# A change to a kernel

A Trainium2 kernel in raw Bass. Each change is traced through the code before it is run; then its result is given, and at the end why.

## The inputs

From the reference program:

~~~python
D_MODEL = 1024
BATCH = 1
SEQ = 256
DEPTH = 2
PLE_DIM = 256
EPS = 1e-6
N_ATTN_HEADS = 8
N_BUCKETS = 32
MAX_DISTANCE = 128
SC_WIDTH = D_MODEL // 2
CONV_WIDTH = 3
SWA_HEADS = N_ATTN_HEADS
SWA_KV_HEADS = 2
SWA_HEAD_DIM = (D_MODEL // 2) // SWA_HEADS
SWA_WINDOW = 128
SWA_BLOCK = 128
SWA_Q_WIDTH = SWA_HEADS * SWA_HEAD_DIM
SWA_KV_WIDTH = SWA_KV_HEADS * SWA_HEAD_DIM
D_IN_EVEN = 3 * SC_WIDTH + SWA_Q_WIDTH + 2 * SWA_KV_WIDTH
MOBA_HEADS = N_ATTN_HEADS
MOBA_HEAD_DIM = D_MODEL // MOBA_HEADS
MOBA_BLOCK = 256
MOBA_TOPK = 3
MOBA_Q_CHUNK = 32
D_FF = ((8 * D_MODEL // 3 + 127) // 128) * 128
N_EXPERTS = 8
TOP_K = 2
D_FF_EXPERT = 7 * D_MODEL // 2
N_EVEN = (DEPTH + 1) // 2
N_ODD = DEPTH // 2
kernel_name = "hybrid_conv_swa_moba_moe_trunk"
_drawn_inputs = setup_inputs
def setup_inputs(seed: int = 0) -> dict:
    key = jax.random.key(seed)
    ks = iter(jax.random.split(key, 40))
    f32 = jnp.float32
    def dense(shape, fan_in):
        return jax.random.normal(next(ks), shape, f32) * (fan_in ** -0.5)
    def gain(shape):
        return 1.0 + 0.05 * jax.random.normal(next(ks), shape, f32)
    return {
        "x": jax.random.normal(next(ks), (BATCH, SEQ, D_MODEL), f32),
        "p": jax.random.normal(next(ks), (DEPTH, BATCH, SEQ, PLE_DIM), f32),
        "rel_bias": 0.5 * jax.random.normal(next(ks), (N_BUCKETS, N_ATTN_HEADS), f32),
        "final_norm": gain((D_MODEL,)),
        "e_norm_mix": gain((N_EVEN, D_MODEL)),
        "e_w_in": dense((N_EVEN, D_MODEL, D_IN_EVEN), D_MODEL),
        "e_conv_w": dense((N_EVEN, CONV_WIDTH, SC_WIDTH), CONV_WIDTH),
        "e_sinks": 0.5 * jax.random.normal(next(ks), (N_EVEN, SWA_HEADS), f32),
        "e_w_out": dense((N_EVEN, SC_WIDTH + SWA_Q_WIDTH, D_MODEL), SC_WIDTH + SWA_Q_WIDTH),
        "e_norm_ffn": gain((N_EVEN, D_MODEL)),
        "e_ffn_gate": dense((N_EVEN, D_MODEL, D_FF), D_MODEL),
        "e_ffn_up": dense((N_EVEN, D_MODEL, D_FF), D_MODEL),
        "e_ffn_down": dense((N_EVEN, D_FF, D_MODEL), D_FF),
        "e_norm_ple": gain((N_EVEN, D_MODEL)),
        "e_ple_gate": dense((N_EVEN, D_MODEL, D_MODEL), D_MODEL),
        "e_ple_proj": dense((N_EVEN, PLE_DIM, D_MODEL), PLE_DIM),
        "o_norm_mix": gain((N_ODD, D_MODEL)),
        "o_w_qkv": dense((N_ODD, D_MODEL, 3 * D_MODEL), D_MODEL),
        "o_w_o": dense((N_ODD, D_MODEL, D_MODEL), D_MODEL),
        "o_norm_ffn": gain((N_ODD, D_MODEL)),
        "o_router": dense((N_ODD, D_MODEL, N_EXPERTS), D_MODEL),
        "o_exp_gate": dense((N_ODD, N_EXPERTS, D_MODEL, D_FF_EXPERT), D_MODEL),
        "o_exp_up": dense((N_ODD, N_EXPERTS, D_MODEL, D_FF_EXPERT), D_MODEL),
        "o_exp_down": dense((N_ODD, N_EXPERTS, D_FF_EXPERT, D_MODEL), D_FF_EXPERT),
        "o_norm_ple": gain((N_ODD, D_MODEL)),
        "o_ple_gate": dense((N_ODD, D_MODEL, D_MODEL), D_MODEL),
        "o_ple_proj": dense((N_ODD, PLE_DIM, D_MODEL), PLE_DIM),
    }
def setup_inputs(seed=0):
    import zlib
    import numpy as np
    out = dict(_drawn_inputs(seed))
    spreads = {}
    factors = {'e_sinks': 4.742, 'o_norm_ple': 66.872, 'e_norm_ple': 3.262, 'o_norm_mix': 2.96}
    for name, (base, spread) in spreads.items():
        noise = np.random.default_rng([zlib.crc32(name.encode()), seed]).standard_normal(out[name].shape)
        drawn = base * np.exp(spread * noise) if base else spread * noise
        out[name] = jnp.asarray(drawn.astype(out[name].dtype))
    for name, factor in factors.items():
        out[name] = (out[name] * factor).astype(out[name].dtype)
    return out
~~~

## The kernel

This version passes the check below. Parts that the changes do not touch are left out, as marked.

~~~python
from contextlib import ExitStack
import numpy as np
import concourse.bass as bass
from concourse import mybir
F32 = mybir.dt.float32
F32R = mybir.dt.float32r
I32 = mybir.dt.int32
U32 = mybir.dt.uint32
ALU = mybir.AluOpType
ACT = mybir.ActivationFunctionType
AX = mybir.AxisListType.X
P = 128
SEQ, D, HEADS, BUCKETS, PLE = 256, 1024, 8, 32, 256
TT = SEQ // P
KC = D // P
EPS = 1e-6
HALF = 512
MASKED = -1e30
DIAGS = 3 * P
# ... lines 20 to 26 left out
CUT = 7 * P
UP = 2 * CUT
BLOCKS = D_FFE // UP
PARTS = CUT // P
# ... lines 31 to 33 left out
SMALL = P // 2
# ... lines 35 to 39 left out
TILE = 2048
RAW, HI, LO = 6, 4, 3
# ... lines 42 to 47 left out
PROJ1_T = OUT1_T + 4
MOE_T = PROJ1_T + 1
RING = (2, 3, 4, 5, 0, 1, 6, 7)
STEP_TILES = 48
SKIP = 8
DUO_TILES = STEP_TILES * BLOCKS
# ... lines 54 to 59 stand in the diff
CYCLE = 12
assert all(CYCLE % n == 0 for n in (RAW, HI, LO)) and STEP_TILES % len(RING) == 0 and STEP_WIDE % CYCLE == 0
assert all((MOE_T + i) % RAW == RING[i] for i in range(RAW))
C_IDENT, C_TRI, C_IOTA, C_ONES = 0, P, 2 * P, 3 * P
C_BEFORE = 4 * P
C_EIDX = C_BEFORE + EXPERTS * EXPERTS
# ... lines 66 to 91 left out
def trunk(nc, x, p, rel_bias, final_norm, e_norm_mix, e_w_in, e_conv_w, e_sinks, e_w_out,
# ... lines 93 to 101 left out
    with ExitStack() as ctx:
        def sb(name, shape, dt=F32):
            return ctx.enter_context(nc.sbuf_tensor(name, shape, dt))
        def sem(name):
            return ctx.enter_context(nc.semaphore(name))
        raw = sb("raw", [P, RAW, TILE])
        w_hi = sb("w_hi", [P, HI, TILE], F32R)
        w_lo = sb("w_lo", [P, LO, TILE], F32R)
        h = sb("h", [P, TT, D])
        xn = sb("xn", [P, TT, D])
        x_hi = sb("x_hi", [P, KC, SEQ], F32R)
# ... lines 113 to 120 stand in the diff
        ring = [raw[:, i] for i in range(RAW)] + [raw_6[:, :], raw_7[:, :]]
        r_raw = sb("r_raw", [P, KC, EXPERTS])
        r_hl = sb("r_hl", [P, KC, 2, EXPERTS], F32R)
        r_hi, r_lo = r_hl[:, :, 0], r_hl[:, :, 1]
        zeros_r = sb("zeros_r", [P, P], F32R)
        gainT = sb("gainT", [P, KC, 6])
        q_scale = sb("q_scale", [P, TT])
# ... lines 128 to 139 stand in the diff
        work = sb("work", [P, 6 * D])
        gain_rows = work[0:6, 0:D]
        rdiag = score[:, 0, 0:SEQ]
        hg = work[:, 4 * D:6 * D].rearrange("p (t n) -> p t n", t=TT)
        gated_up = work[:, 2 * HALF:3 * HALF]
        proj1 = bias[:, 0:6].rearrange("p h m -> p (h m)")[:, 0:2 * D].rearrange("p (b n) -> p b n", b=4)
        oh = work[0:BUCKETS + 1, 4224:4992]
        taps = work[0:3 * SC // P, 4992:5120]
        p_raw = work[:, 5 * D:6 * D].rearrange("p (l t n) -> p l t n", l=2, t=TT)
# ... lines 149 to 155 left out
        conv_a = work[:, 3712:4224].rearrange("p (j t) -> p j t", j=2)
        q1T = work[:, 0:2 * D].rearrange("p (j t) -> p j t", j=HEADS)
        k1T = work[:, 2 * D:4 * D].rearrange("p (j t) -> p j t", j=HEADS)
        v1 = work[:, 4 * D:6 * D].rearrange("p (t n) -> p t n", t=TT)
        hid = work[:, 0:UP]
        sig = work[:, 2 * D:4 * D].rearrange("p (b n) -> p b n", b=4)
        xg_sb = work[:, 4 * D:5 * D]
        zero_rows = work[:, 4 * D:5 * D]
# ... lines 164 to 176 stand in the diff
        gain = bias.rearrange("p h m -> p (h m)")[:, 2 * D:3 * D]
        route = work[:, 4 * D:5 * D]
        logitT = work[0:2 * EXPERTS, 5 * D:5 * D + SEQ]
        ffn_silu = work[:, 0:D].rearrange("p (t n) -> p t n", t=TT)
        ffn_hid = work[:, D:2 * D].rearrange("p (t n) -> p t n", t=TT)
        ffn_hi = [m_hi[:, 4 * i:4 * i + 4] for i in range(2)]
        ffn_lo = [m_lo[:, 4 * i:4 * i + 4] for i in range(2)]
        jobs = sb("jobs", [P, EXTRA + 1, 2, 2, TT])
# ... lines 185 to 195 left out
        R = lambda a, n: route[:, a:a + n]
# ... lines 197 to 206 left out
        before = cst[:, C_BEFORE:C_EIDX].rearrange("p (e f) -> p e f", e=E)
# ... lines 208 to 231 left out
        is_small = R(984, 8)
        banks = [ctx.enter_context(nc.psum_tensor(f"banks{i}", [P, 2 * HALF], F32)) for i in range(4)]
        bank = [banks[i // 2][:, i % 2 * HALF:(i % 2 + 1) * HALF] for i in range(8)]
        in_halves = lambda a: a.rearrange("p (f n) -> p f n", f=2)
# ... lines 236 to 242 stand in the diff
        gain_rows_loaded, gain_loaded = sem("gain_rows_loaded"), sem("gain_loaded")
        gainT_ready, gainT_made = sem("gainT_ready"), sem("gainT_made")
        rstd_made, rdiag_made = sem("rstd_made"), sem("rdiag_made")
        rrow_ready, rrow_made, rows_scaled = sem("rrow_ready"), sem("rrow_made"), sem("rows_scaled")
# ... lines 247 to 254 left out
        xT_ready, x_hi_made, x_lo_made = sem("xT_ready"), sem("x_hi_made"), sem("x_lo_made")
# ... lines 256 to 260 left out
        scores_ready, negmax_ready, exp_made = sem("scores_ready"), sem("negmax_ready"), sem("exp_made")
        probs_ready, probT_ready, probT_made = sem("probs_ready"), sem("probT_ready"), sem("probT_made")
        oT_ready, oT_hi_made, oT_lo_made = sem("oT_ready"), sem("oT_hi_made"), sem("oT_lo_made")
# ... lines 264 to 294 left out
        def tile_at(i, j=None, b=None):
            n = MOE_T - SKIP + i
            if j is not None:
                n = n + DUO_TILES * j
            return n if b is None else n + STEP_TILES * b
        def wide_tiles(j=None):
            return OPEN_WIDE if j is None else WIDE_AT
        def wide_no(w, j=None, b=None):
            n = MOE_T + w
            if j is not None:
                n = n + STEP_WIDE * BLOCKS * j
# ... lines 306 to 315 stand in the diff
                r = r + (STEP_TILES // len(RING)) * b
            return tile_loaded[slot], 16 * r + 16
        def chunk_of(q, c0=0):
            first = c0 + q // 2 * 2 * P
            return slice(first + q % 2, first + 2 * P, 2) if q < PARTS - 1 else slice(first, first + P)
# ... lines 321 to 338 left out
        TURN_BANKS = {0: (4, 5, 6, 7), 1: (4, 5, 6, 7), 2: (4, 6, 5, 7), 3: (4, 6, 5, 7), 4: (4, 5, 6, 7), 5: (2, 3, 0, 1)}
        def wait_sum(eng, done, b, n):
            eng.wait_ge(*((tile_used, n + 1) if b == 3 else (sum_ready, 3 * done + (b if done == 4 else BANKS.index(b)) + 1)))
        @block.sync
        def _(sp):
            def load(n, src):
                if n >= RAW:
                    sp.wait_ge(lo_made, n - RAW + 1)
                place_tile(n % RAW, src)
            def place_tile(slot, src):
                sp.dma_start(ring[slot][:, 0:src.shape[1] * src.shape[2]].rearrange("p (c n) -> p c n", c=src.shape[1]), src)\
                  .then_inc(tile_loaded[slot], 16)
            def cols_of(w, c0, n, k0=0, k=KC):
                return w[k0 * P:(k0 + k) * P, c0:c0 + n].rearrange("(c p) n -> p c n", p=P)
            def rows_of(w, pair):
                return w[pair * 2 * P:(pair + 1) * 2 * P, :].rearrange("(c p) n -> p c n", p=P)
            for t in range(TT):
                sp.dma_start(h[:, t], x[0, t * P:(t + 1) * P, :]).then_inc(x_loaded[t], 16)
# ... lines 357 to 386 left out
            for i in range(4):
                load(OUT1_T + i, rows_of(o_w_o[0], i))
            load(PROJ1_T, rows_of(o_ple_proj[0], 0))
            eg = o_exp_gate[0].rearrange("e (c p) (b n) -> e b p c n", p=P, n=UP)
            eu = o_exp_up[0].rearrange("e (c p) (b n) -> e b p c n", p=P, n=UP)
            by_block = o_exp_down[0].rearrange("e (b r) n -> e b r n", r=CUT)
            ed = by_block[:, :, 0:(PARTS - 1) * P].rearrange("e b (i p c) n -> e b i p c n", p=P, c=2)
# ... lines 394 to 399 stand in the diff
                    elif i - SKIP == RAW:
                        sp.wait_ge(logitT_ready, 1)
# ... lines 402 to 408 stand in the diff
                else:
# ... lines 410 to 416 stand in the diff
            def down(e, of, ks, at, j, b):
                for k in ks:
                    block = BLOCKS * of + k // 4
                    load_part(ed[e, block, k % 4] if k % 4 < 3 else ed_last[e, block], at + k - ks[0], j, b)
            def second_part(wide, small, of, j, b):
                down(wide, of, range(4), 32, j, b)
                up(eu, small, of, 36, j, b)
                down(wide, of, range(4, 8), 44, j, b)
            def superstep(wide, of, small_was, of_was, small, j, b):
                up(eg, wide, of, 0, j, b)
                down(small_was, of_was, range(8), 8, j, b)
                up(eu, wide, of, 16, j, b)
                up(eg, small, of, 24, j, b)
                second_part(wide, small, of, j, b)
            def wide_of(j):
# ... lines 432 to 446 stand in the diff
                else:
                    k = OPEN_GATE.index(i)
                    load_part(eg[first_small, 0, :, k:k + 1], i, None, None)
            second_part(0, first_small, 0, None, None)
            def pair(j):
                wide, small = wide_of(j), small_of(j)
                superstep(wide, 1, small, 0, small, j, 1)
                sp.wait_ge(jobs_ready, 1)
# ... lines 455 to 458 left out
            last = last_duo(sp)
            with sp.Fori(DUOS - 2, last) as j:
                pair(j)
            wide, small = wide_of(last), small_of(last)
            superstep(wide, 1, small, 0, small, last, 1)
            for k in range(8):
# ... lines 465 to 471 stand in the diff
                sp.wait_ge(late_out if t else early_out, half + 1)
                sp.dma_start(out[0, t * P:(t + 1) * P, cols], xn[:, t, cols]).then_inc(out_stored, 16)
            sp.wait_ge(out_stored, 16 * 4)
        @block.gpsimd
        def _(pool):
            def load_bias(layer):
                for col, n in ((0, 2 * P), (2 * P, P)):
                    pool.dma_start(bias[:, :, col:col + n],
                                   bass.AP(tensor=diag_dram.tensor, offset=layer * DIAGS,
                                           ap=[[1, P], [2 * DIAGS, HEADS], [1, n]])).then_inc(bias_loaded[layer], 16)
# ... lines 482 to 556 left out
            def route_rows():
# ... lines 558 to 572 left out
                with pool.Fori(0, last) as j:
# ... lines 574 to 576 left out
                    pool.dma_start(small_ids[:, :], ids_dram[bass.ds((j + 1) * SMALL + SMALL_ROWS, SMALL), :]).then_inc(ids_loaded, 16)
# ... lines 578 to 607 left out
        def _(act):
# ... lines 609 to 612 left out
            def split(n, at=None, rounds=None, size=TILE):
                at = n if at is None else at
                rounds = n // RAW if rounds is None else rounds
                act.wait_ge(tile_loaded[at % RAW], 16 * rounds + 16)
                act.activation(w_hi[:, at % HI, 0:size], raw[:, at % RAW, 0:size], ACT.Copy).then_inc(hi_made, 1)
# ... lines 618 to 628 left out
            def highs(i, half):
                for g in range(2 * half, 2 * half + 2):
                    act.wait_ge(xT_ready, 4 * i + g + 1)
                    if i == 4:
                        act.activation(x_hi[:, 2 * g:2 * g + 2, :], bank[TURN_BANKS[i][g]][:, :].rearrange("p (k t) -> p k t", k=2),
                                       ACT.Copy).then_inc(x_hi_made, 2)
# ... lines 635 to 638 left out
            def norm(i, between):
                if i == 0:
                    for q in range(4):
                        square(i, q)
                    for l in range(2):
                        act.wait_ge(diag_ready, l + 1)
                        act.activation(diag[:, l * DIAGS:(l + 1) * DIAGS], bank[2 + l][0:HEADS, 0:DIAGS], ACT.Copy).then_inc(diag_copied, 1)
# ... lines 646 to 656 left out
            def row_of_rstd(use):
                act.wait_ge(rrow_ready, use)
                act.activation(rrow[:, :], bank[7][:, 0:SEQ], ACT.Copy).then_inc(rrow_made, 1)
            def attention(layer, lead, extra, late=lambda hd: None):
# ... lines 661 to 670 left out
                def output(hd):
                    act.wait_ge(oT_ready, first + hd + 1)
                    dst, src = head_out(layer, hd, m_hi)
                    act.activation(dst, src, ACT.Copy).then_inc(oT_hi_made, 1)
# ... lines 675 to 680 left out
                for hd in range(HEADS):
# ... lines 682 to 689 left out
                    act.activation(probT[:, hd % 2], bank[6][:, 0:DIAGS], ACT.Copy).then_inc(probT_made, 1)
# ... lines 691 to 694 left out
            def split_q(n):
                act.wait_ge(tile_loaded[n], 16)
                for dst, src in zip(by_group(w_hi[:, n], True), by_group(raw[:, n], False)):
                    ins = act.activation(dst, src, ACT.Copy)
                ins.then_inc(hi_made, 1)
# ... lines 700 to 705 left out
            for j in range(4):
                act.activation(q0T[:, j], bank[j][:, 0:SEQ], ACT.Copy).then_inc(q0_made, 1)
            split(Q0_T + 1 + HI)
            act.wait_ge(tile_used, KV_T + 1)
            act.activation(k0T, bank[4][:, 0:SEQ], ACT.Copy).then_inc(kv0_made, 1)
            act.activation(v0T, bank[4][:, SEQ:2 * SEQ], ACT.Copy).then_inc(kv0_made, 1)
            split(KV_T + HI)
            act.wait_ge(taps_ready, 1)
            act.activation(conv_w[:, :], bank[1][:, 0:12], ACT.Copy).then_inc(taps_made, 1)
            for l in range(2):
                act.wait_ge(pT_ready, l + 1)
                act.activation(p_hi[:, l], bank[6 + l][:, :].rearrange("p (c t) -> p c t", c=2), ACT.Copy).then_inc(p_hi_made, 1)
            act.wait_ge(vT_ready, 1)
            for r in range(2):
                act.activation(v0[:, :, :, r].rearrange("p t g d -> p (t g) d"),
                               bank[5][:, 0:SEQ].rearrange("p (u d) -> p u d", d=SWA_D), ACT.Copy).then_inc(v0_made, 1)
            act.wait_ge(r_weighted, 1)
            act.activation(r_hi, r_raw[:, :, :], ACT.Copy).then_inc(r_hi_made, 1)
            def conv_copy(n):
                act.wait_ge(tile_used, CONV_T + n + 1)
                i, part = n // 3, n % 3
                if part == 0:
                    if i:
                        act.wait_ge(conv_made, 1)
                    act.activation(c_sb, bank[(3 * i) % 4][:, :].rearrange("p (j t) -> p j t", j=2), ACT.Copy).then_inc(c_made, 1)
            def conv_rest(n):
                i, part = n // 3, n % 3
                if part == 2:
                    act.wait_ge(conv_made, i + 1)
                    act.activation(m_hi[:, 2 * i:2 * i + 2], conv_a, ACT.Copy).then_inc(conv_hi_made, 1)
# ... lines 736 to 766 left out
            def ffn_turned(b, parity, banks, cols=HALF):
                for t in range(TT):
                    act.wait_ge(hid_turned, TT * b + t + 1)
                    act.activation(ffn_hi[parity][:, 0:cols // P, t * P:(t + 1) * P],
                                   bank[banks[t]][:, 0:cols].rearrange("p (c t) -> p c t", t=P), ACT.Copy).then_inc(hid_hi_made, 1)
# ... lines 772 to 807 left out
            def early_half(half):
# ... lines 809 to 811 left out
                act.activation(xn[:, 0, cols], hg[:, 0, cols], ACT.Copy, scale=rstd[:, 0:1]).then_inc(early_out, 1)
# ... lines 813 to 834 left out
            act.dma_start(y_dram[SMALL_ROWS + (DUOS - 1) * SMALL:, :].rearrange("(j p) d -> p j d", p=SMALL),
                          zero_rows[0:SMALL].unsqueeze(1).broadcast_to((SMALL, EXTRA + 1, D))).then_inc(y_stored, 16)
# ... lines 837 to 843 left out
            def qkv_tile(i):
# ... lines 845 to 849 left out
                if part == 1:
                    act.activation(q1T[:, 2 * pair:2 * pair + 2], bank[i % 4][:, :].rearrange("p (j t) -> p j t", j=2),
                                   ACT.Copy).then_inc(q1_made, 1)
# ... lines 853 to 869 left out
            act.activation(logitT, bank[0][0:2 * EXPERTS, 0:SEQ], ACT.Copy).then_inc(logitT_made, 1)
            act.wait_ge(rstd_made, 5)
            for t in range(TT):
                act.activation(xn[:, t], h[:, t], ACT.Copy, scale=rstd[:, t:t + 1]).then_inc(rows_scaled, 1)
            act.wait_ge(route_exp_ready, 1)
            for t in range(TT):
                act.activation(route[:, 32 + 8 * t:40 + 8 * t], route[:, 8 * t:8 * t + 8], ACT.Exp,
                               bias=route[:, 24 + t:25 + t]).then_inc(route_exp_made, 1)
            step(OUT1_T + 3)
            load_table(3, ACT.Silu)
            def projected(b):
                act.wait_ge(*((tile_used, PROJ1_T + 1) if b == 3 else (proj_ready, b + 1)))
                act.activation(proj1[:, b], bank[b][:, :], ACT.Copy).then_inc(proj_made, 1)
            def gathered(half, j=None):
                act.wait_ge(gather_ready, half + 1 if j is None else 3 * j + (half + 1))
                src = bank[half + (4 if j is None else 0)]
# ... lines 886 to 889 left out
            def gathered_small(j=None):
                act.wait_ge(gather_ready, 3 if j is None else 3 * j + 3)
                src = bank[6 if j is None else 5]
                for k in range(KC):
                    ins = act.activation(x_small[:, k, :], src[:, k * SMALL:(k + 1) * SMALL], ACT.Copy,
                                         scale=gainT[:, k, 4:5])
                ins.then_inc(xg_hi_made, 1)
            def used(i, j, b):
                act.wait_ge(tile_used, tile_at(i, j, b) + 1)
            def split_wide(w, j, b):
# ... lines 900 to 906 stand in the diff
            def silu_wide(j, b):
                for g in range(2):
                    act.activation(in_halves(hid[:, g * CUT:(g + 1) * CUT]), halves_of(g), ACT.Silu).then_inc(e_silu_made, 1)
            def turned_wide(j, b):
                for g in range(2):
                    act.wait_ge(hidT_ready, 2 * steps_done(j, b) + (g + 1))
                    act.activation(hidT_hi[:, g * PARTS:(g + 1) * PARTS], turned(2 * g if j is None else g), ACT.Copy).then_inc(hidT_hi_made, 1)
            def silu_small(at=2):
                act.activation(in_halves(hid_s), halves_of(at), ACT.Silu).then_inc(s_silu_made, 1)
            def turned_small(s):
                act.wait_ge(s_turned, s)
                act.activation(hidT_s, turned(2), ACT.Copy).then_inc(s_hidT_made, 1)
            def y_wide(j, used_no):
                act.wait_ge(y_stored, 48 * j + 32)
                act.wait_ge(tile_used, used_no + 1)
                for half in range(2):
                    act.activation(y_sb[:, half * HALF:(half + 1) * HALF], bank[6 + half], ACT.Copy).then_inc(y_made, 1)
            def second_part(j, b, turn_next=False, placing=False):
# ... lines 925 to 933 left out
                if placing:
                    act.wait_ge(pickT_ready, 1)
                    act.activation(place, bank[0], ACT.Copy).then_inc(place_made, 1)
                for w in range(20, 24):
                    next_wide(w, j, b)
            def step_of(b, j, first=False, final=False):
# ... lines 940 to 952 left out
                if first:
                    act.wait_ge(s_y_made, 2 * j + 2)
                    for half in range(2):
                        act.dma_start(y_dram[bass.ds(j * SMALL + SMALL_ROWS, SMALL), half * HALF:(half + 1) * HALF],
                                      y_s[half * SMALL:(half + 1) * SMALL]).then_inc(y_stored, 16)
# ... lines 958 to 991 left out
            with act.Fori(DUOS - 2, last) as j:
                step_of(1, j)
                step_of(2, j, first=True)
# ... lines 995 to 1003 stand in the diff
                gate_high(i)
            n = GATE1_T + DUO_TILES * nj
            norm(5, lambda: gate_high(3))
# ... lines 1007 to 1010 left out
        def _(pe):
# ... lines 1012 to 1024 left out
            def wait_high(n):
                pe.wait_ge(hi_made, n + 1)
# ... lines 1027 to 1095 left out
            def attention(layer, qT_of, kT_of, v_of, lead, extra, out_tile):
                def scores(hd):
# ... lines 1098 to 1106 left out
                    pe.matmul(b[:, P:DIAGS], q[:, P:SEQ], k, start=True, stop=True).then_inc(scores_ready, 1)
                def output(hd):
# ... lines 1109 to 1118 left out
                    pe.matmul(o[:, P:SEQ], v[1], pT[:, 2 * P:DIAGS], start=False, stop=True).then_inc(oT_ready, 1)
# ... lines 1120 to 1392 left out
            def proj(kk, banks):
                wait_tile(PROJ1_T)
# ... lines 1395 to 1449 left out
            def turn_wide(g, j, b):
                pe.wait_ge(e_hid_made, 2 * steps_done(j, b) + (g + 1))
                for q in range(PARTS):
                    mm = pe.transpose(banks[2 * g if j is None else g][:, q * P:(q + 1) * P], hid[:, chunk_of(q, g * CUT)], ident)
                mm.then_inc(hidT_ready, 1)
            def turn_hid(s):
                pe.wait_ge(s_hid_made, s)
                for q in range(PARTS):
                    mm = pe.transpose(banks[2][:, q * P:(q + 1) * P], hid_s[:, chunk_of(q)], ident)
                mm.then_inc(s_turned, 1)
# ... lines 1460 to 1467 stand in the diff
                def product(x, w, fs=range(4), start=False, stop=False):
                    for f in fs:
                        mm = pe.matmul(bank[first + f][:, 0:CUT // 2], x[:, k], w[:, f], start=start, stop=stop)
                    return mm
# ... lines 1472 to 1480 left out
                    product(xw_hi, hi, start=k == 0)
                if rows is not None and k % 4 == 0:
                    pe.wait_ge(xg_lo_made, k // 4 + 1)
                product(xw_lo, hi)
# ... lines 1485 to 1491 stand in the diff
                        mm = pe.matmul(bank[first + f][half * SMALL:(half + 1) * SMALL, 0:CUT // 2], x_small[:, k, :], w[:, 2 * half + f],
                                       start=k == 0, stop=k == KC - 1, tile_position=(0, half * SMALL), skip_group_check=True)
                mm.then_inc(tile_used, 1)
            def wide_down(k, i, j, b, start=False, stop=False):
                w = 16 + k
                parts = wide_tile(w, D)
                c0 = PARTS * (k // 4) + 2 * (k % 4)
# ... lines 1499 to 1510 left out
                for half in range(2):
                    product(half, 1, 0)
                wait_tile(wide_no(w, j, b))
# ... lines 1514 to 1520 stand in the diff
                for kk in range(chunks):
                    for half in range(2):
                        mm = pe.matmul(bank[4][half * SMALL:(half + 1) * SMALL, :], hidT_s[:, 2 * (k % 4) + kk, rows],
                                       w[:, kk, half * HALF:(half + 1) * HALF], start=(k, kk) == (0, 0), stop=(k, kk) == (7, chunks - 1),
                                       tile_position=(0, half * SMALL), skip_group_check=True)
# ... lines 1526 to 1614 left out
            nj = last + 1
            gate(5, wide_no(0, nj), GATE1_T)
        @block.vector
        def _(ve):
# ... lines 1619 to 1623 left out
            def split(n, at=None, size=TILE):
                at = n if at is None else at
                if at is not n or n >= LO:
                    ve.wait_ge(tile_used, n - LO + 1)
                ve.wait_ge(hi_made, n + 1)
# ... lines 1629 to 1648 left out
            def lows(i, halves=(0, 1), pairs=(0, 1)):
                for k in [4 * half + c for half in halves for c in range(2 * pairs[0], 2 * pairs[-1] + 2)]:
                    ve.wait_ge(x_hi_made, KC * i + k // 2 * 2 + 2)
                    if i == 4:
                        if k % 2 == 0:
                            ve.tensor_tensor(x_lo[:, k:k + 2, :], bank[TURN_BANKS[i][k // 2]][:, :].rearrange("p (k t) -> p k t", k=2),
                                             x_hi[:, k:k + 2, :], ALU.subtract).then_inc(x_lo_made, 2)
                        continue
                    src = bank[TURN_BANKS[i][k // 2]][:, (k % 2) * SEQ:(k % 2 + 1) * SEQ]
                    ve.scalar_tensor_tensor(out=x_lo[:, k, :], in0=src, scalar=gainT[:, k, i:i + 1], in1=x_hi[:, k, :],
                                            op0=ALU.mult, op1=ALU.subtract).then_inc(x_lo_made, 1)
# ... lines 1660 to 1692 left out
            def add_banks(first, done, n, quarters=QUARTERS):
                for half, t in quarters:
                    wait_sum(ve, done, 2 * t + half, n)
                    at, src = h[:, t, half * HALF:(half + 1) * HALF], bank[first + 2 * t + half][:, :]
                    ve.tensor_tensor(at, at, src, ALU.add).then_inc(h_ready, 1)
            def attention(layer, scale, lead, extra, early=lambda hd: None):
                first = layer * HEADS
                def maxima(hd):
                    a = first + hd
                    s, st = score[:, a % 2], stat[:, a % 2]
                    ve.wait_ge(scores_ready, a + 1)
# ... lines 1704 to 1718 left out
                def output(hd):
                    ve.wait_ge(oT_hi_made, first + hd + 1)
                    dst, src = head_out(layer, hd, m_lo)
                    ve.tensor_tensor(dst, src, head_out(layer, hd, m_hi)[0], ALU.subtract).then_inc(oT_lo_made, 1)
                if layer == 1:
                    lead()
                def probabilities(hd):
# ... lines 1726 to 1732 left out
                    ve.tensor_scalar(s[:, P:DIAGS], s[:, P:DIAGS], st[:, 4, 1:2], None, ALU.mult).then_inc(probs_ready, 1)
# ... lines 1734 to 1758 left out
            def split_q(n):
                ve.wait_ge(hi_made, n + 1)
# ... lines 1761 to 1781 left out
            for l in range(2):
                ve.wait_ge(p_hi_made, l + 1)
                ve.tensor_tensor(p_lo[:, l], bank[6 + l][:, :].rearrange("p (c t) -> p c t", c=2), p_hi[:, l],
                                 ALU.subtract).then_inc(p_lo_made, 1)
            ve.wait_ge(r_hi_made, 1)
            ve.tensor_tensor(r_lo, r_raw[:, :, :], r_hi, ALU.subtract).then_inc(r_lo_made, 1)
# ... lines 1788 to 1795 left out
            def conv_tile(n):
# ... lines 1797 to 1799 left out
                if part == 1:
                    ve.wait_ge(c_made, i + 1)
                    link(ve.tensor_tensor(cu[:, 2 * i:2 * i + 2, 2:SEQ + 2], c_sb, ps, ALU.mult))
                    for tap in range(3):
                        for j in range(2):
                            src, w = cu[:, 2 * i + j, tap:tap + SEQ], conv_w[:, 4 * tap + 2 * i + j:4 * tap + 2 * i + j + 1]
# ... lines 1806 to 1839 left out
            def ffn_low(b, parity, banks, cols=HALF):
                for t in range(TT):
                    ve.wait_ge(hid_hi_made, TT * b + t + 1)
                    at = (slice(None), slice(0, cols // P), slice(t * P, (t + 1) * P))
                    ve.tensor_tensor(ffn_lo[parity][at], bank[banks[t]][:, 0:cols].rearrange("p (c t) -> p c t", t=P),
                                     ffn_hi[parity][at], ALU.subtract).then_inc(hid_lo_made, 1)
# ... lines 1846 to 1945 left out
            for t in range(TT):
                ve.tensor_scalar(pick[:, t], iota, pos1[:, t, 0:1], -1.0, ALU.subtract, ALU.is_equal).then_inc(pick_made, 1)
# ... lines 1948 to 1962 left out
            def name_experts():
# ... lines 1964 to 1967 left out
                for t in range(TT):
                    ve.tensor_scalar(pick_s[:, t], iota[:, 0:SMALL], small_pos[:, t:t + 1], -1.0, ALU.subtract, ALU.is_equal)                        .then_inc(pick_made, 1)
# ... lines 1970 to 1988 left out
            def gathered(half, j=None):
                ve.wait_ge(xg_hi_made, half + 1 if j is None else 3 * j + (half + 1))
                src = bank[half + (4 if j is None else 0)]
# ... lines 1992 to 2005 left out
            def lo(w, j=None, b=None):
                back, size = w - LO, wide_size(w % STEP_WIDE)
                i = wide_tiles(j)[w] if w < STEP_WIDE else STEP_TILES + WIDE_AT[w - STEP_WIDE]
                if back < 0 and j is None:
                    ve.wait_ge(tile_used, wide_no(back) + 1)
                elif back < 0:
                    ve.wait_ge(tile_used, tile_at(STEP_TILES + back, j, b + (-1)) + 1)
# ... lines 2013 to 2019 stand in the diff
                ve.wait_ge(e_silu_made, 2 * steps_done(j, b) + 2)
                for g in range(2):
                    part = in_halves(hid[:, g * CUT:(g + 1) * CUT])
                    ve.tensor_tensor(part, part, halves_of(g + 2 if j is None else g), ALU.mult).then_inc(e_hid_made, 1)
            def low_wide(g, j, b):
                ve.wait_ge(hidT_hi_made, 2 * steps_done(j, b) + (g + 1))
                at = slice(g * PARTS, (g + 1) * PARTS)
                ve.tensor_tensor(hidT_lo[:, at], turned(2 * g if j is None else g), hidT_hi[:, at], ALU.subtract).then_inc(hidT_lo_made, 1)
            def hidden_small(j, b):
                ve.wait_ge(tile_used, tile_at(43, j, b) + 1)
# ... lines 2030 to 2101 left out
            ve.wait_ge(jobs_ready, 1)
            ve.wait_ge(y_stored, 48 * last + 32)
            gated_picks(last)
            step_of(1, last, final=True)
# ... lines 2106 to 2112 stand in the diff
            gate_low(0)
            gate_low(1)
            scattered()
            lows(5)
            gate_low(2)
            ve.wait_ge(tile_used, GATE1_T + DUO_TILES * nj + 1)
            gate_low(LO)
# ... lines 2120 to 2138 left out
~~~

## The check

Each version is built for the chip and then run in the instruction-level simulator with its race detector on. The run must end, and the outputs must be finite and agree with the reference within bounds. A version can fail by a data race, a semaphore race, a deadlock, NaN or inf, wrong values, a read of memory that it has not written, or a refusal by the build. The simulator fills memory that was never written with NaN and refuses most reads of bytes that still belong to an earlier tile. The race detector takes semaphore waits and drains, with what follows from them, as order. Queue order serves between TensorE's matmuls and transposes, except in the row-tile case below; on another engine it does not order a compute instruction's write after an earlier compute instruction's read, whatever the distance. It also counts as data races, when nothing orders them, two engines on one PSUM bank and 32-partition quadrant, reads included; two matmuls from different row tiles of one tiling mode into one bank and quadrant; and two Pool instructions in which different Q7 cores both read or both write the same 16 partitions, the cores being counted from each operand's start partition. A wait on an engine's compute instruction covers its earlier compute instructions. Most reads of SBUF or PSUM bytes last written under another tensor's name are refused, padding included.

## Change 1, to the kernel above

~~~diff
--- before.py
+++ after.py
@@ -54,6 +54,7 @@
 GATE1_T = MOE_T
 WIDE_AT = (*range(0, 8), *range(16, 24), *range(32, 36), *range(44, 48))
 OPEN_UP = (16, 17, 19, 21, 23, 24, 26, 27)
+SPARE_AT = OPEN_UP[:4]
 OPEN_GATE = (18, 20, 22, 25, 28, 29, 30, 31)
 OPEN_WIDE = (*range(8, 16), *OPEN_UP, *range(32, 36), *range(44, 48))
 STEP_WIDE = len(WIDE_AT)
@@ -113,8 +114,9 @@
         with nc.sbuf_tensor("x_lo", [P, KC, SEQ], F32R) as x_lo:
             pass
         raw_6 = sb("raw_6", [P, TILE])
-        m_hi = sb("m_hi", [P, KC, SEQ], F32R)
-        m_lo = sb("m_lo", [P, KC, SEQ], F32R)
+        with nc.sbuf_tensor("m_hi", [P, KC, SEQ], F32R) as m_hi, nc.sbuf_tensor("m_lo", [P, KC, SEQ], F32R) as m_lo:
+            pass
+        spare_m = sb("spare_m", [P, 2, KC * SEQ])
         with nc.sbuf_tensor("p_hi", [P, 2, 2, SEQ], F32R) as p_hi, nc.sbuf_tensor("p_lo", [P, 2, 2, SEQ], F32R) as p_lo:
             pass
         raw_7 = sb("raw_7", [P, TILE])
@@ -128,12 +130,13 @@
         rrow = sb("rrow", [P, SEQ])
         cst = sb("cst", [P, C_END])
         rel = sb("rel", [BUCKETS + 1, HEADS])
-        bias = sb("bias", [P, HEADS, DIAGS])
+        bias_scores = sb("bias_scores", [P, (HEADS + 4) * DIAGS])
+        bias = bias_scores[:, 0:HEADS * DIAGS].rearrange("p (h m) -> p h m", h=HEADS)
         sink = sb("sink", [P, HEADS])
         conv_w = sb("conv_w", [P, 3 * SC // P])
         ssq = sb("ssq", [P, 4, TT])
         rstd = sb("rstd", [P, TT])
-        scores = sb("scores", [P, 4, DIAGS])
+        scores = bias_scores[:, HEADS * DIAGS:].rearrange("p (b n) -> p b n", b=4)
         score, probT = scores[:, 0:2], scores[:, 2:4]
         stat = sb("stat", [P, 2, 5, TT])
         diag = probT[0:HEADS].rearrange("p b n -> p (b n)")
@@ -164,13 +167,14 @@
         y_of = [[xn[:, 0], xn[:, 1]], [bias.rearrange("p h m -> p (h m)")[:, 2 * D:3 * D], work[:, 4 * D:5 * D]]]
         y_sb = work[:, 2 * D:3 * D]
         y_s = work[:, 3 * D:3 * D + HALF]
-        pick = work[:, 3 * D:3 * D + 2 * P].rearrange("p (t s) -> p t s", t=TT)
-        pick_s = work[:, 3 * D + 2 * P:3 * D + 3 * P].rearrange("p (t s) -> p t s", t=TT)
+        pick = work[:, 5504:5504 + 2 * P].rearrange("p (t s) -> p t s", t=TT)
+        pick_s = work[:, 5504 + 2 * P:5504 + 3 * P].rearrange("p (t s) -> p t s", t=TT)
         pick_g = work[:, 2 * D:2 * D + 4 * P].rearrange("p (q t s) -> p q t s", q=2, t=TT)
+        spares = [work[:, UP:2 * UP], bias_scores[:, 2 * D:2 * D + UP], spare_m[:, 0], spare_m[:, 1]]
         place = work[:, 3 * D + 4 * P:4 * D]
         hid_s = work[:, 5 * D:5 * D + CUT]
-        x_small = scores.rearrange("p b n -> p (b n)")[:, 0:KC * SMALL].rearrange("p (k t) -> p k t", k=KC)
-        hidT_s = scores.rearrange("p b n -> p (b n)")[:, KC * SMALL:KC * SMALL + CUT].rearrange("p (q t) -> p q t", q=PARTS)
+        x_small = bias_scores[:, 11 * DIAGS - P:12 * DIAGS].rearrange("p (k t) -> p k t", k=KC)
+        hidT_s = bias_scores[:, HEADS * DIAGS:HEADS * DIAGS + CUT].rearrange("p (q t) -> p q t", q=PARTS)
         xw_hi, xw_lo = x_hi[:, :, 0:P], x_hi[:, :, P:2 * P]
         hidT_hi = m_hi.rearrange("p a (b s) -> p (a b) s", s=P)[:, 0:2 * PARTS]
         hidT_lo = m_lo.rearrange("p a (b s) -> p (a b) s", s=P)[:, 0:2 * PARTS]
@@ -236,7 +240,7 @@
         halves_of = lambda n: in_halves(banks[n][:, :])[:, :, 0:CUT // 2]
         turned = lambda n: banks[n][:, 0:CUT].rearrange("p (c t) -> p c t", t=P)
         scatter_bank = {(0, 0): bank[6], (0, 1): bank[0], (1, 0): bank[7], (1, 1): bank[1]}
-        tile_loaded = [sem(f"tile_loaded{i}") for i in range(len(RING))]
+        tile_loaded = [sem(f"tile_loaded{i}") for i in range(len(RING) + len(SPARE_AT))]
         hi_made, lo_made, tile_used = sem("hi_made"), sem("lo_made"), sem("tile_used")
         x_loaded, cst_loaded = [sem("x_loaded0"), sem("x_loaded1")], sem("cst_loaded")
         diag_in_loaded, aux_loaded = sem("diag_in_loaded"), sem("aux_loaded")
@@ -306,10 +310,19 @@
             return n if b is None else n + STEP_WIDE * b
         def wide_size(w):
             return UP if w < 16 else TILE if w % 4 < 3 else TILE // 2
+        def ring_no(i):
+            return i - sum(s < i for s in SPARE_AT)
+        def spare(i, j):
+            return j is None and i in SPARE_AT
+        def raw_of(i, j):
+            return spares[SPARE_AT.index(i)] if spare(i, j) else ring[RING[(ring_no(i) if j is None else i - len(SPARE_AT)) % len(RING)]]
         def landed(i, j=None, b=None):
-            slot = RING[i % len(RING)]
+            if spare(i, j):
+                return tile_loaded[len(RING) + SPARE_AT.index(i)], 16
+            n = ring_no(i) if j is None else i - len(SPARE_AT)
+            slot = RING[n % len(RING)]
             r = len(range(slot, MOE_T, RAW)) if slot < RAW else 0
-            r = r + i // len(RING) - SKIP // len(RING)
+            r = r + n // len(RING) - SKIP // len(RING)
             if j is not None:
                 r = r + (DUO_TILES // len(RING)) * j
             if b is not None:
@@ -394,6 +407,10 @@
             ed_last = by_block[:, :, (PARTS - 1) * P:].rearrange("e b (c p) n -> e b p c n", p=P)
             def slot_free(i, j, b):
                 was = i - len(RING)
+                if spare(i, j):
+                    q = SPARE_AT.index(i)
+                    sp.wait_ge(*((scores_ready, 2 * HEADS) if q == 0 else (oT_ready, 2 * HEADS) if q == 1 else (tile_used, PROJ1_T)))
+                    return
                 if j is None and was < SKIP:
                     if i - SKIP < RAW:
                         sp.wait_ge(lo_made, MOE_T - RAW + (i - SKIP) + 1)
@@ -402,7 +419,9 @@
                     else:
                         sp.wait_ge(tile_used, MOE_T)
                     return
-                if was < 0:
+                if j is None:
+                    was = next(t for t in range(SKIP, i) if t not in SPARE_AT and ring_no(t) == ring_no(i) - len(RING))
+                elif was < 0:
                     was, b = was + STEP_TILES, b + (-1)
                 if was in wide_tiles(j):
                     sp.wait_ge(lo_made, wide_no(wide_tiles(j).index(was), j, b) + 1)
@@ -410,7 +429,8 @@
                     sp.wait_ge(tile_used, tile_at(was, j, b) + 1)
             def load_part(src, i, j, b):
                 slot_free(i, j, b)
-                place_tile(RING[i % len(RING)], src)
+                sp.dma_start(raw_of(i, j)[:, 0:src.shape[1] * src.shape[2]].rearrange("p (c n) -> p c n", c=src.shape[1]), src)\
+                  .then_inc(landed(i, j)[0], 16)
             def up(w, e, of, at, j, b):
                 for k in range(KC):
                     load_part(w[e, of, :, k:k + 1], at + k, j, b)
@@ -432,15 +452,20 @@
                 return sp.value_load(job_int[0:1, bass.ds(j, 1)], min_val=0, max_val=EXPERTS - 1)
             def small_of(j):
                 return sp.value_load(job_int[0:1, bass.ds(j + MOST, 1)], min_val=0, max_val=EXPERTS - 1)
-            up(eg, 0, 0, SKIP, None, None)
+            for k in range(RAW):
+                load_part(eg[0, 0, :, k:k + 1], SKIP + k, None, None)
+            for k in range(len(SPARE_AT)):
+                load_part(eu[0, 0, :, k:k + 1], SPARE_AT[k], None, None)
+            for k in range(RAW, KC):
+                load_part(eg[0, 0, :, k:k + 1], SKIP + k, None, None)
             for t in range(TT):
                 sp.wait_ge(rows_scaled, t + 1)
                 sp.dma_start(xn_dram[t * P:(t + 1) * P, :], xn[:, t]).then_inc(xn_stored, 16)
-            for k in range(2):
-                load_part(eu[0, 0, :, k:k + 1], OPEN_UP[k], None, None)
             sp.wait_ge(ids_ready, 1)
             first_small = sp.value_load(job_int[0:1, MOST:MOST + 1], min_val=0, max_val=EXPERTS - 1)
             for i in range(18, 32):
+                if i in SPARE_AT:
+                    continue
                 if i in OPEN_UP:
                     k = OPEN_UP.index(i)
                     load_part(eu[0, 0, :, k:k + 1], i, None, None)
@@ -465,7 +490,7 @@
                 down(small, 1, range(k, k + 1), STEP_TILES + k, last, 1)
             for i in range(4):
                 sp.wait_ge(tile_used, tile_at(STEP_TILES + i, last, 1) + 1)
-                place_tile(RING[i], rows_of(o_ple_gate[0], i))
+                place_tile(RING[(STEP_TILES + i - len(SPARE_AT)) % len(RING)], rows_of(o_ple_gate[0], i))
             for b in range(4):
                 t, half = b // 2, b % 2
                 cols = slice(half * HALF, (half + 1) * HALF)
@@ -900,7 +925,7 @@
                 size = wide_size(w % STEP_WIDE)
                 i = wide_tiles(j)[w] if w < STEP_WIDE else STEP_TILES + WIDE_AT[w - STEP_WIDE]
                 act.wait_ge(*landed(i, j, b))
-                act.activation(w_hi[:, (MOE_T + w) % HI, 0:size], ring[RING[i % len(RING)]][:, 0:size], ACT.Copy).then_inc(hi_made, 1)
+                act.activation(w_hi[:, (MOE_T + w) % HI, 0:size], raw_of(i, j)[:, 0:size], ACT.Copy).then_inc(hi_made, 1)
             def next_wide(w, j, b):
                 used(wide_tiles(j)[w - HI], j, b)
                 split_wide(w, j, b)
@@ -995,9 +1020,8 @@
             step_of(1, last, final=True)
             nj = last + 1
             def gate_high(i):
-                at = RING[i]
-                act.wait_ge(tile_loaded[at], 16 * (len(range(at, MOE_T, RAW)) + (DUO_TILES // len(RING)) * nj) + 16)
-                act.activation(w_hi[:, (GATE1_T + i) % HI], ring[at], ACT.Copy).then_inc(hi_made, 1)
+                act.wait_ge(*landed(STEP_TILES + len(RING) + i, last, 1))
+                act.activation(w_hi[:, (GATE1_T + i) % HI], raw_of(STEP_TILES + len(RING) + i, last), ACT.Copy).then_inc(hi_made, 1)
             turned_small(steps_done(last, 2))
             y_wide(last, tile_at(47, last, 1))
             for i in range(3):
@@ -1460,8 +1484,8 @@
             def wide_tile(w, n):
                 return [a.rearrange("p (c n) -> p c n", n=n) for a in
                         (w_hi[:, (MOE_T + w) % HI, 0:wide_size(w)], w_lo[:, (MOE_T + w) % LO, 0:wide_size(w)])]
-            def raw_tile(i, size, n):
-                return ring[RING[i % len(RING)]][:, 0:size].rearrange("p (c n) -> p c n", n=n)
+            def raw_tile(i, j, size, n):
+                return raw_of(i, j)[:, 0:size].rearrange("p (c n) -> p c n", n=n)
             def wide_up(first, k, i, j, b, rows=None):
                 w = wide_tiles(j).index(i)
                 hi, lo = wide_tile(w, CUT // 2)
@@ -1485,7 +1509,7 @@
                 wait_tile(wide_no(w, j, b))
                 product(xw_hi, lo, stop=k == KC - 1).then_inc(tile_used, 1)
             def small_up(k, i, j, b, first=4):
-                w = raw_tile(i, UP, CUT // 2)
+                w = raw_tile(i, j, UP, CUT // 2)
                 pe.wait_ge(*landed(i, j, b))
                 for f in range(2):
                     for half in range(2):
@@ -1514,7 +1538,7 @@
                 product(0, 0, 1, end=stop and k == 7)
                 product(1, 0, 1, end=stop and k == 7).then_inc(tile_used, 1)
             def small_down(k, i, j, b):
-                w = raw_tile(i, TILE if k % 4 < 3 else TILE // 2, D)
+                w = raw_tile(i, j, TILE if k % 4 < 3 else TILE // 2, D)
                 rows = slice(k // 4 * SMALL, (k // 4 + 1) * SMALL)
                 chunks = 2 if k % 4 < 3 else 1
                 pe.wait_ge(*landed(i, j, b))
@@ -2013,7 +2037,7 @@
                 else:
                     ve.wait_ge(tile_used, tile_at(wide_tiles(j)[back], j, b) + 1)
                 ve.wait_ge(hi_made, wide_no(w, j, b) + 1)
-                ve.tensor_tensor(w_lo[:, (MOE_T + w) % LO, 0:size], ring[RING[i % len(RING)]][:, 0:size],
+                ve.tensor_tensor(w_lo[:, (MOE_T + w) % LO, 0:size], raw_of(i, j)[:, 0:size],
                                  w_hi[:, (MOE_T + w) % HI, 0:size], ALU.subtract).then_inc(lo_made, 1)
             def hidden_wide(j, b):
                 ve.wait_ge(tile_used, tile_at(OPEN_UP[-1] if j is None else 23, j, b) + 1)
@@ -2106,7 +2130,7 @@
             nj = last + 1
             def gate_low(i):
                 ve.wait_ge(hi_made, wide_no(i, nj) + 1)
-                ve.tensor_tensor(w_lo[:, (GATE1_T + i) % LO], ring[RING[i]], w_hi[:, (GATE1_T + i) % HI], ALU.subtract)\
+                ve.tensor_tensor(w_lo[:, (GATE1_T + i) % LO], raw_of(STEP_TILES + len(RING) + i, last), w_hi[:, (GATE1_T + i) % HI], ALU.subtract)\
                     .then_inc(lo_made, 1)
             ve.wait_ge(tile_used, tile_at(47, last, 1) + 1)
             small_sums(tile_at(STEP_TILES + 7, last, 1))
~~~

### Trace

1. The diff, hunk by hunk.
- `SPARE_AT` = (16, 17, 19, 21).
- `m_hi` and `m_lo` are released, and `spare_m` takes their 16 KiB.
- `bias` (3072 columns) and `scores` (1536) become views of `bias_scores` (4608).
- `pick` and `pick_s` move to `work` 5504..5888. `spares` is added. `x_small` becomes `bias_scores` 4096..4608 and `hidT_s` 3072..3968.
- `tile_loaded` has 12 entries.
- `ring_no`, `spare` and `raw_of` are new, and `landed` is renumbered.
- `slot_free`, `load_part` and the opening load order change.
- The last four `o_ple_gate` loads go to `RING[(STEP_TILES + i - 4) % 8]`.
- `split_wide`, `gate_high`, `raw_tile`, `small_up`, `small_down`, `lo` and `gate_low` read through `raw_of`.

2. Space. `spare_m` is 2·2048·4 = 16 KiB over 8 + 8 KiB released. `bias_scores` equals the two old tensors. There is no net growth.

3. `spare_m` under its own name. Spares 2 and 3 are written by DMA and read by `split_wide`, `lo`, all as `spare_m`. Their DMAs wait for `(tile_used, PROJ1_T)`, which is met when the four OUT1 tiles, the last readers of `m_hi`/`m_lo` among the tiles, are used. `turned_wide` later writes `m_hi` again and its readers use `m_hi`. `hidT_hi` is 14·128 = 1792 columns, all rewritten. This closes on that wait.

4. Spare 0 is `work` 1792..3584, over `q1T` and `k1T`. PE reads those for scores, and `scores_ready` = 16 covers both layers. `place` starts at 3584, so the ranges only touch. `pick_g` at 2048 overlaps, but the printed `gated_picks(last)` writes it only right before the final `step_of`. Tile 16 is consumed as wide tile 8, early in the opening step.

5. Spare 1 is `bias_scores` 2048..3840: the tail of `bias` and both `score` buffers. It waits for `oT_ready` = 16. PE reaches that after the last probabilities were turned, which DVE made from `bias` and `score`. `probT` starts at 3840, outside. `proj1` ends at 2048, outside. Does norm 4 write `rdiag` (3072..3328)? `highs` and `lows` for i = 4 apply no gain; the remaining lines are left out. `x_small` at 4096 misses both spare 1 and `hidT_s`, which ends at 3968.

6. `pick` at 5504 overlaps `hid_s` (5120..6016) and misses `logitT` (5120..5376) and `route` (4096..5120). `silu_small` comes after the small gate tiles, which need the gathered `x_small`, so the gather has already read `pick_s`. Whether anything later reads `pick` is in omitted lines.

7. Ring numbers. Tiles 8..15 keep numbers 8..15, slots 2, 3, 4, 5, 0, 1, 6, 7. Tile 18 has number 16, slot 2, and `was` resolves to tile 8. Tile 22 has 18, `was` 10. Tile 32 has 28, `was` 24. Tile 47 has 43, slot `RING[3]` = 5. The next tile, 0 of b = 1, has n = -4: slot `RING[4]` = 0, and r adds -1 - 1 + 6 = 4. Global number 44 gives 44 // 8 - 1 = 4. They agree. In a superstep i = 0 has `was` = -8, so tile 40 of the step before, number 36, slot `RING[4]`. It matches.

8. Load order. Tiles 8..13 go first, then the four spares, then 14 and 15. The spares wait for attention and OUT1 events, which need no tile loaded after them. Tiles 14 and 15 keep their `logitT_ready` and `MOE_T` waits. No cycle appears.

9. The final gate tiles. The last tail tiles are 48..55 with n = 44..51. Gate tile i has n = 52 + i, so its slot is `RING[(52 + i) % 8]` = `RING[4 + i]`: 0, 1, 6, 7. `place_tile(RING[(STEP_TILES + i - len(SPARE_AT)) % len(RING)]` gives (44 + i) % 8 = 4 + i, the same slots. `landed` gives one round above tile 48 + i. The counts and slots agree between SP, ACT and DVE.

10. But what lies under those slots? Before, the gate tiles sat in `ring[RING[0..3]]` = slots 2, 3, 4, 5, all in `raw`. Now gate tile 2 is in slot 6, `raw_6`, and gate tile 3 in slot 7, `raw_7`. `x_lo` is allocated in a `with` that ends with `pass`, and `raw_6 = sb("raw_6", [P, TILE])` follows at once: 8·256·4 = 8192 bytes against 2048·4 = 8192 bytes, the same bytes.

11. Is `x_lo` written again while gate tile 2 is needed? DVE runs `gate_low(0)`, `gate_low(1)`, `scattered()`, `lows(5)`, `gate_low(2)`. `lows(5)` takes the branch `scalar_tensor_tensor(out=x_lo[:, k, :], ...)` for k = 0..7, which covers all 8192 bytes. Then `gate_low(2)` reads `raw_of(STEP_TILES + len(RING) + 2, last)`, which is `raw_6`. Those bytes were last written under the name `x_lo`.

12. Could the DMA land after `lows(5)` and restore the name? ACT runs `gate_high(0..2)` before `norm(5, ...)`; `gate_high(2)` waits for the full DMA increment. `lows(5)` waits for `x_hi_made`, made by that norm's `highs`. So DMA into `raw_6`, then the ACT read, then the DVE write of `x_lo` is the fixed order. `w_hi` of gate 2 is right, but `w_lo` would be x_lo minus w_hi.

13. Is there also a race? `gate_low(2)` waits only for `hi_made`, reached before the norm, so nothing makes DVE's read wait for the last `x_lo` write. The Trainium skill's VectorE page says a same-engine read after write is not made safe by the DRAIN. The race detector may name the same instruction. The read itself is refused whatever the timing, since earlier `x_lo` columns are under the other name as well.

14. Gate tile 3 in `raw_7` lies over `p_hi`/`p_lo`, last used for layer 1's projection before the MoE. `gate_low(LO)` reads only what the DMA wrote. It closes.

15. Weighing. The opening numbering and the spares close on the printed waits, apart from the omitted lines named. The sure fault is the rotation of the tail by four slots, which puts gate tile 2 under `x_lo`. It is met on every schedule at `gate_low(2)`, late in the run. The forecast is a refused read of bytes that now belong to `x_lo`, with a reported race on the same access as second choice.

Verdict before the run: it reads memory that it has not written, or goes out of bounds (chance of passing: 4 in 100).

### Result

The version failed with a data race.

~~~text
RaceCondition: Single-core race (core 0)
READ(raw_6) without proper synchronization with prior op WRITE(x_lo) which is DVE instruction #715, but this READ is only synchronized with DVE instructions through #714.
Prior Instruction I-13637 : DVE TensorScalarPtr wait:S[x_hi_made]>=42 out=[dt.float32r@x_lo_set:[[2048, 128], [1, 256]]] in=[dt.float32@banks1_set:[[1024, 128], [1, 256]], dt.float32@gainT_set+5:[[48, 128], [1, 1]], dt.float32r@x_hi_set:[[2048, 128], [1, 256]]] op0=AluOpType.mult reverse0=False op1=AluOpType.subtract reverse1=False apply_transpose=False is_tensor_scalar_addr=False is_scalar_tensor_tensor=True is_tensor_tensor_scan=False negate_second_output=False  update:S[x_lo_made]++1
Current Instruction I-13655 : DVE TensorTensor wait:S[hi_made]>=R[DVE_tmp_13652] out=[dt.float32r@w_lo_set+2048:[[6144, 128], [1, 2048]]] in=[dt.float32@raw_6_set:[[2048, 128], [1, 2048]], dt.float32r@w_hi_set+4096:[[8192, 128], [1, 2048]]] op=AluOpType.subtract  update:S[lo_made]++1
Prior Instruction Traceback:
  File
~~~

## Trying a fix

Steps 11 and 13 found it. I-13637 is the k = 0 write of `lows(5)`: `x_hi_made` 42, DVE #715. I-13655 is `gate_low(2)` reading `raw_6`, covered only through #714. The repair reads `raw_6` before `scattered()`, so that the norm's chain orders that read before the `x_lo` writes.

~~~diff
--- before.py
+++ after.py
@@ -2137,7 +2137,7 @@
             gate_low(0)
             gate_low(1)
+            gate_low(2)
             scattered()
             lows(5)
-            gate_low(2)
             ve.wait_ge(tile_used, GATE1_T + DUO_TILES * nj + 1)
             gate_low(LO)
~~~

Gate tile 2 is split while `raw_6` still holds its DMA. `gate_high(2)` already precedes `norm(5, ...)`, and the three `w_lo` slots are free after tile 47, so no cycle or count changes. Queue order would not protect the read from `lows(5)`; the likely chain from the sums of `scattered()` through PE and ACT to `x_hi_made` does. That chain sits partly in omitted lines, and a later use of slots 0, 1 or 7 may still hide a fault. Chance of passing: 86 in 100.

The patched version passed the check.

The pass confirms that `gate_low(2)` before `scattered()` closes the race and that no other fault shows under the check; the patched version was not run on a chip. The patch cures the fault and keeps all of the change. DVE now waits for gate tile 2's `hi_made` before it starts `scattered()`. The chain behind `x_hi_made` rests partly on left-out lines. The tiles' placement is another place to mend.

## Why change 1 failed

The deciding rule is from the check's text: queue order serves between TensorE's matmuls and transposes, except in the row-tile case, while on DVE order comes from waits and drains. Before change 1, `place_tile(RING[i], ...)` used slots 2 to 5, all in `raw`, so no `x_lo` write could reach a gate tile.

A chip would be harmed as well (not run). The weight bytes are being or have been overwritten by the time of that read, so `w_lo` is not the low part. A wait for the `x_lo` writes before that read would not help, since the weight bytes would then be gone.

The trace in hindsight. Steps 9 to 12 found the right pair. Step 13 saw the missing wait, then set it aside with "The read itself is refused whatever the timing", and step 15 ranked the race second. That ranking was assumed: nothing in the trace tested which of two objections to one access comes first. The printed code already showed the race as certain on every schedule: `gate_low` has the single wait `ve.wait_ge(hi_made, wide_no(i, nj) + 1)`, satisfied before norm 5.

The order of the two calls was itself open to mending: step 12 had shown that `gate_high(2)` comes before the norm, and the patched version moves `gate_low(2)` ahead of it too. The slot arithmetic of steps 7 and 9 recounts correctly.

To carry over. When a change rotates ring slots, map the last tiles back to physical buffers and look for a write under the overlaid name between the load and the final read. If that final read is on an engine other than TensorE and no wait or drain makes it follow the write, forecast the race before a stale-bytes refusal, as this check reported it.
